# A change to a kernel

A Trainium2 kernel in Tile. Each change is traced through the code before it is run; then its result is given, and at the end why.

## The inputs

From the reference program:

~~~python
D_MODEL = 1024
BATCH = 1
SEQ = 1024
DEPTH = 1
N_META = 16
CHUNK = 64
META_PAD = CHUNK - N_META
HG_HEADS = 8
HG_DK = 128
HG_DV = 128
ML_HEADS = 4
ML_DK = 128
ML_DV = 256
CONV_W = 4
FG_BIAS_LO = 3.0
FG_BIAS_HI = 6.0
N_EXPERTS = 64
TOP_K = 8
N_GROUPS = 8
TOPK_GROUPS = 4
D_EXPERT = 256
ROUTED_SCALE = 2.5
MOE_BLOCK = 256
DN_ALPHA = (2.0 * DEPTH) ** 0.25
DN_BETA = (8.0 * DEPTH) ** -0.25
EPS = 1e-5
HG_KW = HG_HEADS * HG_DK
HG_VW = HG_HEADS * HG_DV
ML_KW = ML_HEADS * ML_DK
ML_VW = ML_HEADS * ML_DV
IN_SPLITS = (HG_KW, HG_KW, HG_VW, HG_VW, ML_KW, ML_KW, ML_VW, ML_VW, ML_HEADS, ML_HEADS, D_MODEL, D_MODEL)
IN_WIDTH = sum(IN_SPLITS)
kernel_name = 'hybrid_hgrn2_mlstm_moe_block'
_drawn_inputs = setup_inputs
def setup_inputs(seed: int = 0) -> dict:
    key = jax.random.key(seed)
    ks = jax.random.split(key, 27)
    nrm = lambda k, shp: jax.random.normal(k, shp, jnp.float32)
    L = DEPTH
    return {
        'x': nrm(ks[0], (BATCH, SEQ, D_MODEL)),
        'meta_tokens': nrm(ks[1], (N_META, D_MODEL)),
        'ln_emb_g': 1.0 + 0.02 * nrm(ks[2], (D_MODEL,)),
        'ln_emb_b': 0.02 * nrm(ks[3], (D_MODEL,)),
        'w_in': nrm(ks[4], (L, D_MODEL, IN_WIDTH)) * D_MODEL ** -0.5,
        'hg_lb_logits': 0.5 * nrm(ks[5], (DEPTH + 1, HG_KW)),
        'hg_norm_g': 1.0 + 0.02 * nrm(ks[6], (L, HG_VW)),
        'ml_conv_w': nrm(ks[7], (L, CONV_W, 2 * ML_KW)) * CONV_W ** -0.5,
        'ml_conv_b': 0.02 * nrm(ks[8], (L, 2 * ML_KW)),
        'ml_ig_bias': 0.1 * nrm(ks[9], (L, ML_HEADS)),
        'ml_fg_bias': jnp.linspace(FG_BIAS_LO, FG_BIAS_HI, ML_HEADS, dtype=jnp.float32)[None, :] + 0.1 * nrm(ks[10], (L, ML_HEADS)),
        'ml_norm_g': 1.0 + 0.02 * nrm(ks[11], (L, ML_VW)),
        'w_branch_a': nrm(ks[12], (L, HG_VW, D_MODEL)) * HG_VW ** -0.5 * DN_BETA,
        'w_branch_b': nrm(ks[13], (L, ML_VW, D_MODEL)) * ML_VW ** -0.5 * DN_BETA,
        'w_out': nrm(ks[14], (L, D_MODEL, D_MODEL)) * D_MODEL ** -0.5 * DN_BETA,
        'ln1_g': 1.0 + 0.02 * nrm(ks[15], (L, D_MODEL)),
        'ln1_b': 0.02 * nrm(ks[16], (L, D_MODEL)),
        'w_router': nrm(ks[17], (L, D_MODEL, N_EXPERTS)) * D_MODEL ** -0.5,
        'router_bias': 0.01 * nrm(ks[18], (L, N_EXPERTS)),
        'w_exp_gate': nrm(ks[19], (L, N_EXPERTS, D_MODEL, D_EXPERT)) * D_MODEL ** -0.5,
        'w_exp_up': nrm(ks[20], (L, N_EXPERTS, D_MODEL, D_EXPERT)) * D_MODEL ** -0.5,
        'w_exp_down': nrm(ks[21], (L, N_EXPERTS, D_EXPERT, D_MODEL)) * D_EXPERT ** -0.5 * DN_BETA,
        'w_sh_gate': nrm(ks[22], (L, D_MODEL, D_EXPERT)) * D_MODEL ** -0.5,
        'w_sh_up': nrm(ks[23], (L, D_MODEL, D_EXPERT)) * D_MODEL ** -0.5,
        'w_sh_down': nrm(ks[24], (L, D_EXPERT, D_MODEL)) * D_EXPERT ** -0.5 * DN_BETA,
        'ln2_g': 1.0 + 0.02 * nrm(ks[25], (L, D_MODEL)),
        'ln2_b': 0.02 * nrm(ks[26], (L, D_MODEL)),
    }
def setup_inputs(seed=0):
    import zlib
    import numpy as np
    out = dict(_drawn_inputs(seed))
    spreads = {}
    factors = {'hg_norm_g': 4.322,
     'ml_conv_b': 5.835,
     'ml_ig_bias': 64.0,
     'ml_norm_g': 4.747,
     'ln2_g': 7.889,
     'ln2_b': 7.871}
    for name, (base, spread) in spreads.items():
        noise = np.random.default_rng([zlib.crc32(name.encode()), seed]).standard_normal(out[name].shape)
        drawn = base * np.exp(spread * noise) if base else spread * noise
        out[name] = jnp.asarray(drawn.astype(out[name].dtype))
    for name, factor in factors.items():
        out[name] = (out[name] * factor).astype(out[name].dtype)
    return out
~~~

## The kernel

This version passes the check below. Parts that the changes do not touch are left out, as marked.

~~~python
import math
from contextlib import ExitStack
import numpy as np
import concourse.bass as bass
import concourse.tile as tile
from concourse import mybir
from concourse.masks import make_identity
F32 = mybir.dt.float32
F32R = mybir.dt.float32r
BF16 = mybir.dt.bfloat16
I32 = mybir.dt.int32
U8 = mybir.dt.uint8
AF = mybir.ActivationFunctionType
OP = mybir.AluOpType
PSUM = bass.MemoryType.PSUM
DRAM = bass.MemoryType.DRAM
P = 128
D = 1024
KT = 8
NM = 16
T = 1024
L = NM + T
NT = 8
# ... lines 24 to 65 left out
def block_kernel(tc, A, out):
# ... lines 67 to 93 left out
    def rsqrt(y, v, shape):
        for _ in rsqrt_steps(y, v, shape):
            pass
    def rsqrt_steps(y, v, shape):
# ... lines 98 to 107 left out
        for _ in range(3):
# ... lines 109 to 114 left out
    psum = pool("psum", 1, space=PSUM)
# ... lines 116 to 125 left out
    def layer_norm_stats(x, n):
        st = small.tile([P, 2, 6], F32, name="ln_st")
        for j in range(2):
            nc.vector.bn_stats(st[:n, j], x[:, j * 512:(j + 1) * 512])
        mv = small.tile([P, 2], F32, name="ln_mv")
        nc.vector.bn_aggr(mv[:n], st[:n])
        sc = small.tile([P, 3], F32, name="ln_sc")
        nc.vector.tensor_scalar(sc[:n, 2:3], mv[:n, 1:2], EPS, None, op0=OP.add)
        rsqrt(sc[:n, 0:1], sc[:n, 2:3], (n, 1))
        nc.vector.scalar_tensor_tensor(sc[:n, 1:2], mv[:n, 0:1], -1.0, sc[:n, 0:1], op0=OP.mult, op1=OP.mult)
        return sc
    def layer_norm(o, x, g, b, n, mul, add):
        sc = layer_norm_stats(x, n)
        nc.scalar.activation(o, x, AF.Identity, bias=sc[:n, 1:2], scale=sc[:n, 0:1])
        mul.tensor_mul(o, o, g[:n])
        add.tensor_add(o, o, b[:n])
    def transpose_split(dst_h, dst_l, src, n):
        for half in range(2):
            pt = psum.tile([P, 4, P], F32, name="tr", tag="tr", bufs=2)
# ... lines 145 to 147 left out
            hs = slice(half * 4, half * 4 + 4)
            nc.scalar.activation(dst_h[:, hs, :], pt[:, :, :n], AF.Copy)
# ... lines 150 to 152 left out
        pl, tag, bufs = raws[turn[0] % len(raws)]
# ... lines 154 to 156 left out
    def split_weights(src, ahead, take=None, on_pool=()):
        res = []
        take = take or (lambda j: [wpool.tile([P, 1024], F32R, name="w" + q, tag="w" + q, bufs=6) for q in "hl"])
        with tc.high_priority(ahead) if ahead else ExitStack():
            for j, v in enumerate(src):
# ... lines 162 to 165 left out
                nc.scalar.activation(h, raw, AF.Copy)
# ... lines 167 to 170 left out
    def load_slab(src, c0):
        pairs = split_weights([src[k * 256:(k + 1) * 256, c0:c0 + 512].rearrange("(k p) n -> p k n", p=P)
                               for k in range(KT // 2)], 3000)
        hs = [t[:, c:c + 512] for t, _ in pairs for c in (0, 512)]
        ls = [t[:, c:c + 512] for _, t in pairs for c in (0, 512)]
# ... lines 176 to 188 left out
    def proj_t(slab, j, t0, n):
        hs, ls = slab
        pm = psum.tile([P, 512], F32, name="mm", tag="mm", bufs=3)
        c = slice(j * P, (j + 1) * P)
# ... lines 193 to 196 left out
    def proj_n(slab, t0, n, between=lambda k: None):
        hs, ls = slab
        pm = psum.tile([P, 512], F32, name="mm", tag="mm", bufs=3)
# ... lines 200 to 207 left out
    def stage_tile():
        return stage.tile([P, 512], F32, name="st", tag="st", bufs=6)
    def copy_out(dst, c0):
        def emit(pm, t0, n):
            s = stage_tile()
            if n == NM:
                nc.scalar.activation(s[:n], pm[32:32 + n], AF.Copy)
                nc.vector.tensor_add(s[:n], pm[:n], s[:n])
            else:
                nc.scalar.activation(s[:n], pm, AF.Copy)
            nc.sync.dma_start(dst[t0:t0 + n, c0:c0 + 512], s[:n])
        return emit
    def embed(lnp):
# ... lines 221 to 230 left out
        def split_w(j):
            h, l = (wpool.tile([P, 1024], F32R, name="w" + q, tag="w" + q, bufs=6) for q in "hl")
            parts[j] = h, l
            nc.scalar.activation(h, raw[j], AF.Copy)
            (nc.gpsimd if j % 4 in SLAB_POOL else nc.vector).tensor_sub(l, raw[j], h.bitcast(F32))
        def slab_of(s):
            return [tuple(parts[4 * s + k // 2][q][:, k % 2 * 512:k % 2 * 512 + 512] for k in range(KT)) for q in range(2)]
# ... lines 238 to 247 left out
        def stats(i):
            x = xs[i]
            n = x.shape[0]
            st = small.tile([P, 2, 6], F32, name="ln_st")
            for j in range(2):
                nc.vector.bn_stats(st[:n, j], x[:, j * 512:(j + 1) * 512])
            mv = small.tile([P, 2], F32, name="ln_mv")
            nc.vector.bn_aggr(mv[:n], st[:n])
# ... lines 256 to 258 left out
        def root(i):
            mv, sc = stat[i]
            nc.vector.tensor_scalar(sc[:, 0:1], mv[:, 1:2], EPS, None, op0=OP.add)
            yield
            yield from rsqrt_steps(sc[:, 1:2], sc[:, 0:1], (xs[i].shape[0], 1))
        def scaled(i):
# ... lines 265 to 268 left out
            else:
                nc.scalar.activation(x, x, AF.Copy, scale=y)
# ... lines 271 to 274 left out
        def turn(i):
            n = xs[i].shape[0]
            for half in range(2):
                turned[i, half] = pt = psum.tile([P, 4, P], F32, name="tr", tag="tr", bufs=2)
# ... lines 279 to 281 left out
        def parts_of(i, half):
            n = xs[i].shape[0]
            t0 = 0 if i < 0 else NM + i * P
            hs = slice(half * 4, half * 4 + 4)
            pt = turned[i, half]
            nc.scalar.activation(hH[:, hs, t0:t0 + n], pt[:, :, :n], AF.Copy)
# ... lines 288 to 291 left out
        def among(big, steps):
            for f in big:
                f()
                for _ in range(LN_SPREAD):
                    next(steps, None)
            for _ in steps:
# ... lines 298 to 366 left out
    def f_slab(s):
        slab = load_slab(w_in, FA + s * 512)
        for j in range(4):
            f = s * 4 + j
            for t0, n in GROUPS:
                pm = proj_t(slab, j, t0, n)
                st = stage_tile()
                nc.scalar.activation(st[:, :n], pm, AF.Sigmoid)
                nc.scalar.activation(st[:, :n], st[:, :n], AF.Identity, bias=lb[:, f:f + 1], scale=om[:, f:f + 1])
                nc.sync.dma_start(fT[f * P:(f + 1) * P, t0:t0 + n], st[:, :n])
    def q_slab(s):
        slab = load_slab(w_in, QA + s * 512)
        for j in range(4):
            f = s * 4 + j
            for g in range(2):
                pm = proj_t(slab, j, NM + g * 512, 512)
                st = stage_tile()
                nc.scalar.activation(st, pm, AF.Copy)
                nc.sync.dma_start(qT[f * P:(f + 1) * P, g * 512:(g + 1) * 512], st)
    def gates_slab(s):
        slab = load_slab(w_in, GATES + s * 512)
        for j in range(4):
            f = s * 4 + j
            for g in range(2):
                pm = proj_t(slab, j, NM + g * 512, 512)
                st = stage_tile()
                nc.scalar.activation(st, pm, AF.Sigmoid)
                nc.sync.dma_start(sgT[f * P:(f + 1) * P, g * 512:(g + 1) * 512], st)
    def conv_slab(convp, is_k):
        slab = load_slab(w_in, KB if is_k else QB)
        scale = 1.0 if is_k else 128 ** -0.5
        for j in range(4):
# ... lines 399 to 402 left out
            for t0, n in GROUPS:
                pm = proj_t(slab, j, t0, n)
                nc.scalar.activation(raw[:, 3 + t0:3 + t0 + n], pm, AF.Copy)
# ... lines 406 to 424 left out
    def mlstm_gates(tmp):
# ... lines 426 to 439 left out
        for i in range(2):
            hi = gw[:, :, 32 * i:32 * i + 4]
            nc.scalar.activation(hi, raw[:, :, 4 * i:4 * i + 4], AF.Copy)
# ... lines 443 to 445 left out
        for t0, n in GROUPS:
            pm = psum.tile([P, 512], F32, name="mm", tag="mm", bufs=3)
# ... lines 448 to 450 left out
            for i, dst in ((0, igr), (1, xr)):
                q = slice(32 * i, 32 * i + 4)
                nc.scalar.activation(tr[q, t0:t0 + n], pm[64 + 32 * i:68 + 32 * i, :n], AF.Copy)
# ... lines 454 to 467 left out
        for q in (slice(0, 4), slice(32, 36)):
            nc.scalar.activation(sel2[q], eye.to_broadcast([4, 4, P]), AF.Copy)
        nc.vector.tensor_mul(diag[:, :, 0], mr[:, None, NM - 1::P].to_broadcast([4, 4, 9]), eye.to_broadcast([4, 4, 9]))
        nc.vector.tensor_mul(diag[:, :, 1], br[:, None, NM - 1::P].to_broadcast([4, 4, 9]), eye.to_broadcast([4, 4, 9]))
        nc.scalar.activation(br2[0:4], br, AF.Copy)
        nc.vector.tensor_sub(br2[32:36], br, br2[0:4].bitcast(F32))
        pt = psum.tile([P, 4, P], F32, name="tr", tag="tr", bufs=2).rearrange("p a b -> p (a b)")
# ... lines 475 to 481 left out
        pe = psum.tile([P, 4, P], F32, name="tr", tag="tr", bufs=2).rearrange("p a b -> p (a b)")
# ... lines 483 to 493 left out
    def ps_sc():
        return psum.tile([P, 512], F32, name="sc", tag="sc", bufs=2)
    def ps_tr():
        return psum.tile([P, 4, P], F32, name="tr", tag="tr", bufs=2)
    def ps_o():
        return psum.tile([P, 512], F32, name="po", tag="po", bufs=1)
    def rt(shape, tag, bufs=1, dt=F32):
# ... lines 501 to 503 left out
    def mlstm_head(h, vaug):
        k = rt([P, L], "a0")
        q = rt([P, 8, P], "a1")
        nc.sync.dma_start(k, kbT[h * P:(h + 1) * P, :])
        nc.sync.dma_start(q.rearrange("p c t -> p (c t)"), qbT[h * P:(h + 1) * P, :])
        va, vm = vaug
        hs = slice(h * 256, h * 256 + 256)
        nc.sync.dma_start(va[:, :, 0:256], tok(vB[NM:L, hs]))
        nc.sync.dma_start(vm[:, 0:256], vB[0:NM, hs])
        og = rt([P, 8, 256], "og")
        nc.sync.dma_start(og, tok(oB[:, hs]))
        dd = rt([P, 8, P], "a2")
        wq = rt([P, 8, P], "a3")
        for g in range(2):
            rb = ps_sc()
            nc.tensor.matmul(rb, sel2[:, h, :], br2[:, NM + g * 512:NM + (g + 1) * 512], start=True, stop=True)
            rb = rb.rearrange("p (c t) -> p c t", t=P)
            nc.vector.tensor_add(dd[:, 4 * g:4 * g + 4], rb, cmask[:, None, :].to_broadcast([P, 4, P]))
            for i in range(4):
                c = 4 * g + i
                nc.scalar.activation(wq[:, c], rb[:, i], AF.Exp, bias=ends[:, h, 0, c:c + 1])
                nc.scalar.activation(dd[:, c], dd[:, c], AF.Exp, bias=colt[:, c + 1, 0, h:h + 1])
        for g in range(2):
            sc = ps_sc()
            for i in range(4):
                c = 4 * g + i
                nc.tensor.matmul(sc[:, i * P:(i + 1) * P], k[:, NM + c * P:NM + (c + 1) * P], q[:, c],
                                 start=True, stop=True)
            nc.vector.tensor_mul(dd[:, 4 * g:4 * g + 4], sc.rearrange("p (c t) -> p c t", t=P), dd[:, 4 * g:4 * g + 4])
        nc.vector.tensor_mul(wq, wq, q)
        kn = rt([P, 8, P], "a5")
        pt = ps_tr()
        nc.tensor.transpose(pt[:NM, 0], k[:, 0:NM], ident)
        knm = rt([NM, P], "knm")
        nc.scalar.activation(knm, pt[:NM, 0], AF.Copy, scale=ws[:NM, 0, h:h + 1])
        for g in range(2):
            pt = ps_tr()
            for i in range(4):
                c = 4 * g + i
                if c == 7:
                    continue
                nc.tensor.transpose(pt[:, i], k[:, NM + c * P:NM + (c + 1) * P], ident)
                nc.scalar.activation(kn[:, c], pt[:, i], AF.Copy, scale=ws[:, c + 1, h:h + 1])
        hn = rt([P, 8, 257], "hn")
        cst = None
        for c in range(9):
            if c:
                po = ps_o()[:, :257]
                nc.tensor.matmul(po, dd[:, c - 1], va[:, c - 1], start=True, stop=False)
                nc.tensor.matmul(po, wq[:, c - 1], cst, start=False, stop=True)
                nc.scalar.activation(hn[:, c - 1], po, AF.Copy)
            if c < 8:
                pu = ps_tr().rearrange("p a b -> p (a b)")[:, :257]
                if c == 0:
                    nc.tensor.matmul(pu, knm, vm, start=True, stop=True)
                else:
                    nc.tensor.matmul(pu, kn[:, c - 1], va[:, c - 1], start=True, stop=True)
                nst = rt([P, 257], "cst", 2)
                if c == 0:
                    nc.vector.tensor_copy(nst, pu)
                else:
                    nc.vector.scalar_tensor_tensor(nst, cst, dec[:, h, c - 1:c], pu, op0=OP.mult, op1=OP.add)
                cst = nst
        sm = rt([P, 6, 8], "sm", 2)
        mv = rt([P, 8, 2], "mv", 2)
        for c in range(8):
            bs = small.tile([P, 6], F32, name="bs")
            nc.vector.bn_stats(bs, hn[:, c, 0:256])
            nc.vector.bn_aggr(mv[:, c], bs)
        nc.vector.scalar_tensor_tensor(sm[:, 0], hn[:, :, 256], -1.0, hn[:, :, 256], op0=OP.mult, op1=OP.max)
        nc.vector.tensor_max(sm[:, 0], sm[:, 0], enm[:, :, h])
        nc.vector.reciprocal(sm[:, 1], sm[:, 0])
        nc.vector.tensor_mul(sm[:, 2], sm[:, 1], sm[:, 1])
        nc.vector.tensor_mul(sm[:, 2], sm[:, 2], mv[:, :, 1])
        nc.vector.tensor_scalar(sm[:, 2], sm[:, 2], EPS, None, op0=OP.add)
        rsqrt(sm[:, 3], sm[:, 2], (P, 8))
        nc.vector.tensor_mul(sm[:, 4], sm[:, 3], sm[:, 1])
        nc.vector.scalar_tensor_tensor(sm[:, 5], mv[:, :, 0], -1.0, sm[:, 4], op0=OP.mult, op1=OP.mult)
        for c in range(8):
            nc.scalar.activation(hn[:, c, 0:256], hn[:, c, 0:256], AF.Identity, bias=sm[:, 5, c:c + 1],
# ... lines 584 to 590 stand in the diff
        q = qx[:, :, 0:P]
        nc.sync.dma_start(f, fT[hp, :])
        nc.sync.dma_start(q, qT[hp, :].rearrange("p (c t) -> p c t", t=P))
        v = rt([P, 8, P], "v")
        vm = rt([NM, P], "vm")
        g = rt([P, 8, P], "g")
        nc.sync.dma_start(v, tok(vA[NM:L, hp]))
        nc.sync.dma_start(vm, vA[0:NM, hp])
        nc.sync.dma_start(g, tok(gA[:, hp]))
        k = rt([P, L], "a2")
        nc.vector.tensor_scalar(k, f, -1.0, 1.0, op0=OP.mult, op1=OP.add)
        km = rt([P, NM], "km")
        nc.vector.memset(km[:, NM - 1:NM], 1.0)
        nc.vector.tensor_tensor_scan(km[:, NM - 2::-1], f[:, NM - 1:0:-1], zero[:, :NM - 1], 1.0, op0=OP.mult, op1=OP.add)
        nc.vector.tensor_mul(km, km, k[:, 0:NM])
        pre = f[:, NM:L].rearrange("p (c t) -> p c t", t=P)
        kx = k[:, NM:L].rearrange("p (c t) -> p c t", t=P)
# ... lines 608 to 617 stand in the diff
            B = 1 << lv
            N = 512 // B
            def sp(t):
                r = t.rearrange("p c (n w b) -> p (c n) w b", w=2, b=B)
                return r[:, :, 0, :], r[:, :, 1, :]
            p0, p1 = sp(pre)
            s0, s1 = sp(suf)
            if lv == 0:
                nc.gpsimd.tensor_copy(s0, p1)
                nc.gpsimd.memset(s1, 1.0)
                nc.vector.tensor_mul(p1, p1, p0[:, :, B - 1:B].to_broadcast([P, N, B]))
                continue
            qp = rt([P, N, B], "qp", 2)
            odd = [r.rearrange("p c (n w b) -> p c n w b", w=2, b=B)[:, :, :, 1] for r in (q, pre)]
# ... lines 632 to 638 stand in the diff
                if lv == 6:
                    spans = ((0, 64, 0, 64),)
# ... lines 641 to 649 stand in the diff
                                          sc.rearrange("p (n b) -> p n b", b=B))
            else:
                scc = sc.rearrange("p (c t) -> p c t", t=64)
                if lv == 5:
# ... lines 654 to 660 stand in the diff
            else:
                nc.vector.tensor_mul(s0, s0, p1[:, :, B - 1:B].to_broadcast([P, N, B]))
            nc.vector.tensor_mul(p1, p1, p0[:, :, B - 1:B].to_broadcast([P, N, B]))
        nc.vector.tensor_mul(q, q, pre)
        pt = ps_tr()
        nc.tensor.transpose(pt[:NM, 0], km, ident)
        knm = rt([NM, P], "knm")
        nc.scalar.activation(knm, pt[:NM, 0], AF.Copy)
        kn = rt([P, 8, P], "a5")
        for gg in range(2):
            n = 4 if gg == 0 else 3
            pt = ps_tr()
            for i in range(n):
                nc.tensor.transpose(pt[:, i], suf[:, 4 * gg + i], ident)
            nc.scalar.activation(kn[:, 4 * gg:4 * gg + n], pt[:, :n], AF.Copy)
        sts = rt([P, 8, P], "a2")
        pt = ps_tr()
        nc.tensor.matmul(pt[:, 0], knm, vm, start=True, stop=True)
        nc.vector.tensor_copy(sts[:, 0], pt[:, 0])
        for gg in range(2):
            n = 4 if gg == 0 else 3
            pt = ps_tr()
            for i in range(n):
                c = 4 * gg + i
                nc.tensor.matmul(pt[:, i], kn[:, c], v[:, c], start=True, stop=True)
            for i in range(n):
                c = 4 * gg + i
                nc.vector.scalar_tensor_tensor(sts[:, c + 1], sts[:, c], pre[:, c, P - 1:P], pt[:, i],
                                               op0=OP.mult, op1=OP.add)
        sq = rt([P, P], "sq", 2)
        ss = rt([P, 3, 8], "ss", 2)
        for gg in range(2):
            po = ps_tr() if gg else ps_o().rearrange("p (c t) -> p c t", t=P)
            s4 = slice(4 * gg, 4 * gg + 4)
            for i in range(4):
                c = 4 * gg + i
                nc.tensor.matmul(po[:, i], st[:, c], v[:, c], start=True, stop=False)
                nc.tensor.matmul(po[:, i], q[:, c], sts[:, c], start=False, stop=True)
            for i in range(4):
                nc.scalar.activation(sq, po[:, i], AF.Square, accum_out=ss[:, 0, 4 * gg + i:4 * gg + i + 1])
            nc.vector.tensor_scalar(ss[:, 1, s4], ss[:, 0, s4], 1.0 / P, EPS, op0=OP.mult, op1=OP.add)
            rsqrt(ss[:, 2, s4], ss[:, 1, s4], (P, 4))
            for i in range(4):
                c = 4 * gg + i
                nc.vector.scalar_tensor_tensor(g[:, c], po[:, i], ss[:, 2, c:c + 1], g[:, c], op0=OP.mult, op1=OP.mult)
        nc.sync.dma_start(tok(yA[:, hp]), g)
    with tc.tile_pool(name="tmp", bufs=1) as tmp:
        with tc.high_priority(-GATE_LATER) if GATE_LATER else ExitStack():
            mlstm_gates(tmp)
    with tc.tile_pool(name="reca", bufs=1) as rec:
        zero = rec.tile([P, NM], F32, name="zero")
        kss = [rec.tile([P, 8, P], F32, name=f"kss{i}") for i in range(2)]
# ... lines 713 to 718 stand in the diff
            nc.gpsimd.tensor_copy(lmask[:, lv].rearrange("p (c t) -> p c t", t=64),
                                  lm[:, lv:lv + 1].to_broadcast([P, 8, 64]))
        nc.gpsimd.tensor_copy(lmask[:, 5].rearrange("p (c t) -> p c t", t=P),
                              ident[:, None, :].to_broadcast([P, 4, P]))
        for s in range(2):
            if s:
                natural_slab(IA + s * 512, copy_out(vA, s * 512), True)
            natural_slab(GA + s * 512, gate_out(gA, s * 512, A["hg_norm_g"], True), False, None if s else slab_ga)
# ... lines 727 to 733 stand in the diff
    with tc.tile_pool(name="convp", bufs=1) as convp:
        conv_slab(convp, False)
        conv_slab(convp, True)
    with tc.tile_pool(name="recb", bufs=1) as rec:
        vaug = rec.tile([P, 8, 257], F32, name="vaug"), rec.tile([NM, 257], F32, name="vaugm")
        for v in vaug:
            nc.gpsimd.memset(v[..., 256:257], 1.0)
        for h in range(4):
            mlstm_head(h, vaug)
        for s in range(4):
            gates_slab(s)
    mix.close()
    h1 = dram.tile([T + 2 * P, D], F32, name="h1")
    acc = dram.tile([T + 2 * P, D], F32, name="acc")
    route = pool("route", 1)
    st = route.tile([P, NT, 2, 64], F32, name="st2")
    selb = route.tile([P, NT, 2, 64], BF16, name="selb")
    pos2 = selb.rearrange("p i a e -> p (i a e)").rearrange("p (e i j) -> p e i j", i=NT, j=2)
    bm = pool("bm", 1)
    br_stack = ExitStack()
    def bpool(name, bufs):
        return br_stack.enter_context(tc.tile_pool(name=name, bufs=bufs))
    bp = bpool("bp", 1)
    bn = bpool("bn", 1)
    bz = bpool("bz", 1)
    by = bpool("by", 1)
    def halves_of(q, dt=F32R):
        return [bm.tile([P, 4, 512], dt, name=f"m{q}{i}", tag=f"m{q}{i}") for i in range(2)]
    mh, ml = halves_of("h"), halves_of("l")
    part = bp.tile([P, KT, 512], F32, name="part", tag="part")
    wr = bp.tile([P, KT, P], F32R, name="wr")
    later = tc.high_priority(-LATER)
    later.__enter__()
    rawr = bz.tile([P, 512], F32, name="sg", tag="sg", bufs=2).rearrange("p (k e) -> p k e", e=64)
    nc.sync.dma_start(rawr, A["w_router"].rearrange("(k p) e -> p k e", p=P))
    nc.scalar.activation(wr[:, :, 0:64], rawr, AF.Copy)
    nc.vector.tensor_sub(wr[:, :, 64:128], rawr, wr[:, :, 0:64].bitcast(F32))
    zrow = bn.tile([P, D], F32, name="z", tag="z", bufs=4)
    nc.gpsimd.memset(zrow, 0.0)
    for i in range(2):
        nc.sync.dma_start(h1[T + i * P:T + i * P + P, :], zrow)
        nc.sync.dma_start(acc[T + i * P:T + i * P + P, :], zrow)
    g_ln1 = row_bcast(bp, A["ln1_g"], "g_ln1")
    b_ln1 = row_bcast(bp, A["ln1_b"], "b_ln1")
    rb = row_bcast(bp, A["router_bias"], "rb", 64)
    one64 = bp.tile([P, 64], F32, name="one64")
    nc.vector.memset(one64, 1.0)
    pw = st.rearrange("p i a e -> p i (a e)")
    aux = route.tile([P, NT, 64, 6], BF16, name="aux")
    eid = route.tile([1, 64], I32, name="eid")
    iota1 = route.tile([P, 256], BF16, name="iota1")
    trash = route.tile([P, 2], F32, name="trash")
    consts = route.tile([P, 204], F32, name="rconsts")
    nc.sync.dma_start(consts, A["rconsts"][:, 384:588])
    ones = route.tile([P, P], BF16, name="ones")
    nc.vector.memset(ones, 1.0)
    tri = route.tile([P, P], BF16, name="tri")
    wide = bn.tile([P, D], F32, name="z", tag="z", bufs=4)
    nc.sync.dma_start(wide[:, 0:384], A["rconsts"][:, 0:384])
    nc.vector.tensor_copy(tri, wide[:, 0:P])
    nc.vector.tensor_copy(iota1, wide[:, P:P + 256])
    nc.vector.tensor_copy(trash[:, 0:1], consts[:, 0:1])
    nc.vector.tensor_scalar(trash[:, 1:2], consts[:, 0:1], float(P), None, op0=OP.add)
    iota64 = consts[:, 1:65]
    revk = consts[:, 65:129]
    ecol = consts[:, 129:130]
    kcol = consts[:, 130:131]
    pcolc = consts[:, 131:132]
    icol = consts[:, 132:140]
    caps = consts[:, 140:204]
    ccol = route.tile([P, 1], F32, name="ccol")
    perm = route.tile([P, P], F32, name="perm")
    nc.vector.memset(perm, 0.0)
    nc.vector.tensor_copy(aux[:, :, :, 0], icol[:, :, None].to_broadcast([P, NT, 64]))
    nc.vector.tensor_copy(aux[:, :, :, 1], pcolc[:, :, None].to_broadcast([P, NT, 64]))
    nc.vector.memset(aux[:, :, :, 2], 1.0)
    later.__exit__(None, None, None)
    def routing(scratch):
        pp = ps_sc().rearrange("p (i e) -> p i e", e=64)
        for i in range(NT):
# ... lines 814 to 816 left out
        nc.vector.tensor_mul(st[:, :, 0], pp, selb[:, :, 0])
# ... lines 818 to 831 left out
        for j in range(2):
            js = slice(j * 64, j * 64 + 64)
# ... lines 834 to 839 left out
        for g in range(2):
            pt = ps_tr()
            for j in range(4):
                nc.tensor.transpose(pt[:, j], st[:, 4 * g + j].rearrange("p a e -> p (a e)"), ident)
            stt = scratch[:, g].rearrange("p (j e) -> p j e", e=P)
            nc.scalar.activation(stt, pt, AF.Copy)
            stts.append(stt)
        yield
        for g in range(2):
            ps = ps_sc().rearrange("p (j e) -> p j e", e=P)
# ... lines 850 to 853 left out
        nc.scalar.activation(aux[:, :, :, 3], pw[:, :, 64:128], AF.Copy)
        nc.scalar.activation(pos2[:, :, :, 0].rearrange("p e i -> p i e"), pw[:, :, 0:64], AF.Copy)
        nc.vector.tensor_sub(rest, pw[:, :, 64:128], aux[:, :, :, 3])
        nc.vector.tensor_copy(pos2[:, :, :, 1], pos2[:, :, :, 0])
        nc.scalar.activation(aux[:, :, :, 4], rest, AF.Copy)
        nc.vector.tensor_sub(rest, rest, aux[:, :, :, 4])
        nc.scalar.activation(aux[:, :, :, 5], rest, AF.Copy)
# ... lines 861 to 865 left out
    class Turned:
# ... lines 867 to 874 left out
        def turn(self, k):
# ... lines 876 to 888 left out
            nc.scalar.activation(h, pt, AF.Copy)
# ... lines 890 to 892 left out
    def branch(hf, b, yt, part, mh, ml, between):
        w = A["w_branch_a"] if b == 0 else A["w_branch_b"]
        ts = slice(hf * 512, (hf + 1) * 512)
        for s in range(2):
            wh, wl = load_slab(w, s * 512)
            for j in range(4):
                d = s * 4 + j
                c = slice(j * P, (j + 1) * P)
                sg = bz.tile([P, 512], F32, name="sg", tag="sg", bufs=2)
                nc.sync.dma_start(sg, sgT[b * D + d * P:b * D + (d + 1) * P, ts])
                pm = psum.tile([P, 512], F32, name="mm", tag="mm", bufs=3)
# ... lines 904 to 908 left out
                else:
# ... lines 910 to 912 left out
                    nc.scalar.activation(h, part[:, d], AF.Copy)
                    nc.vector.tensor_sub(l, part[:, d], h.bitcast(F32))
    def output(hf, mh, ml, zs, between):
        for s in range(2):
            wh, wl = load_slab(A["w_out"], s * 512)
            cs = slice(s * 512, (s + 1) * 512)
            for i in range(4):
# ... lines 920 to 922 left out
                pm = psum.tile([P, 512], F32, name="mm", tag="mm", bufs=3)
                tt = slice(i * P, (i + 1) * P)
# ... lines 925 to 928 left out
    class Tokens:
# ... lines 930 to 942 left out
        def turn(self, room=None):
            self.xh, self.xl = [], []
            for half in range(2):
# ... lines 946 to 953 left out
                nc.scalar.activation(h, pt, AF.Copy)
# ... lines 955 to 957 left out
        def scores(self):
# ... lines 959 to 963 left out
            nc.scalar.activation(t, pr[:, 64:128], AF.Copy)
# ... lines 965 to 967 left out
        def gate_up(self, ks=range(KT)):
            hs, ls = shared
            if 0 in ks:
                self.pg = psum.tile([P, 512], F32, name="mm", tag="mm", bufs=3)
            for k in ks:
                c = slice((k % 2) * 512, (k % 2) * 512 + 512)
                mm3(self.pg, self.xh[k], self.xl[k], hs[k // 2][:, c], ls[k // 2][:, c], k == 0, k == KT - 1)
            if KT - 1 in ks:
# ... lines 976 to 979 left out
        def turn_a(self):
            pt = psum.tile([P, 4, P], F32, name="mm", tag="mm", bufs=3)
# ... lines 982 to 985 left out
            nc.scalar.activation(self.ah, pt[:, 0:2], AF.Copy)
            nc.vector.tensor_sub(self.al, pt[:, 0:2], self.ah.bitcast(F32))
        def down(self):
            hs, ls = shared
            for half in range(2):
                py = psum.tile([P, 512], F32, name="sc", tag="sc", bufs=2)
                c = slice(half * 512, half * 512 + 512)
# ... lines 993 to 996 left out
    def top(vals, w, n):
        m8, gt, eq, ct = (bn.tile([P, 8 if q == 0 else w], F32, name=f"top{w}_{q}") for q in range(4))
# ... lines 999 to 1009 left out
    def choose(i, score):
# ... lines 1011 to 1023 left out
        w = st[:, i, 1]
# ... lines 1025 to 1029 left out
    def z_tiles():
        return [bn.tile([P, D], F32, name="z", tag="z", bufs=4) for _ in range(4)]
    def nothing(*_):
# ... lines 1033 to 1085 left out
    shared = [h for h, _ in pairs], [l for _, l in pairs]
# ... lines 1087 to 1150 left out
    with tc.high_priority(1000):
        for _ in steps:
# ... lines 1153 to 1172 left out
    def hl_take(j):
# ... lines 1174 to 1178 left out
        pl, tag, bufs = (wpool, "w", 6) if n < 6 else (ew, "e", 1)
        return tuple(pl.tile([P, 1024], F32R, name=tag + q, tag=tag + q, bufs=bufs) for q in "hl")
    def load_expert(src, ahead=0):
        pairs = split_weights([src[:, j * 1024:(j + 1) * 1024] for j in range(6)], ahead,
                              hl_take, POOL_SPLITS)
        return [h for h, _ in pairs], [l for _, l in pairs]
# ... lines 1185 to 1187 left out
    class Block:
        turn = 0
        def __init__(self, n, idx, wc, before=None):
# ... lines 1191 to 1208 left out
        def gate_up(self, w, ks):
            n = self.n
            if 0 in ks:
                self.w = w
                self.pg = psum.tile([P, 512], F32, name="mm", tag="mm", bufs=3)
            hs, ls = self.w()
            pg = self.pg
            for k in ks:
                c = slice((k % 2) * 512, (k % 2) * 512 + 512)
# ... lines 1218 to 1222 left out
        def act(self):
            n, pg = self.n, self.pg
            if self.packed:
                t = mo.tile([64, 512], F32, name="pk", tag="pk", bufs=2)[:n]
                nc.scalar.activation(t, pg[64:64 + n], AF.Copy)
# ... lines 1228 to 1232 left out
        def turn_a(self):
            n = self.n
            pt = psum.tile([P, 4, P], F32, name="mm", tag="mm", bufs=3)
# ... lines 1236 to 1244 left out
            nc.scalar.activation(self.ah, pt[:, 0:2, :n], AF.Copy)
            nc.vector.tensor_sub(self.al, pt[:, 0:2, :n], self.ah.bitcast(F32))
        def down(self):
# ... lines 1248 to 1250 left out
            for half in range(2):
                py = psum.tile([P, 512], F32, name="sc", tag="sc", bufs=2)
                c = slice(half * 512, half * 512 + 512)
# ... lines 1254 to 1260 left out
                if self.packed:
                    nc.scalar.activation(yh, py[64:64 + n], AF.Copy)
                    nc.vector.tensor_add(yh, py[:n], yh)
                else:
                    nc.scalar.activation(yh, py[:n], AF.Copy)
# ... lines 1266 to 1321 left out
    def split_piece(q):
# ... lines 1323 to 1325 left out
        nc.scalar.activation(h, raw, AF.Copy)
# ... lines 1327 to 1495 left out
    def act_sums(i):
        nc.scalar.activation(dump, zs[i], AF.Copy, accum_out=sm[i][:, 0:1])
        nc.scalar.mul(sm[i][:, 1:2], sm[i][:, 0:1], -1.0 / D)
        nc.scalar.activation(dump, zs[i], AF.Square, bias=sm[i][:, 1:2], accum_out=sm[i][:, 2:3])
    def root(g):
# ... lines 1501 to 1516 left out
        for _ in range(3):
# ... lines 1518 to 1531 left out
    def finish(i):
        if i in ADD_DVE:
            nc.vector.scalar_tensor_tensor(zs[i], zs[i], factor[i], b_ln2, op0=OP.mult, op1=OP.add)
        else:
            nc.scalar.activation(zs[i], zs[i], AF.Copy, scale=factor[i])
# ... lines 1537 to 1541 left out
    with tc.manual_schedule(engines={mybir.EngineType.DVE, mybir.EngineType.Activation, mybir.EngineType.Pool}):
        for kind, i in TAIL:
# ... lines 1544 to 1549 left out
            else:
                steps = [root(i)] if i else []
                for f in kind:
                    f_, j = f[0], int(f[1])
                    (sums if f_ == "S" else centred)(j)
                    for _ in range(SPREAD):
                        for st_ in steps:
                            next(st_, None)
                for st_ in steps:
                    for _ in st_:
# ... lines 1560 to 1576 left out
def level_masks():
    m = np.zeros((P, 6, 64), np.float32)
    s = np.arange(P)[:, None]
    for lv in range(5):
        B = 1 << lv
        t = np.array([t for t in range(P) if (t // B) % 2])[None, :]
        m[:, lv] = (s // B) % 2 == 0
        m[:, lv] *= s // B + 1 == t // B
# ... lines 1585 to 1634 left out
~~~

## The check

Each version is built for the chip and then run in the instruction-level simulator with its race detector on. The run must end, and the outputs must be finite and agree with the reference within bounds. A version can fail by a data race, a semaphore race, a deadlock, NaN or inf, wrong values, a read of memory that it has not written, or a refusal by the build. The simulator fills memory that was never written with NaN and refuses most reads of bytes that still belong to an earlier tile. Tile gives a tile its slot at its first write; tiles of one tag take their slots in the order in which the code first writes them, while other ready work may be reordered; a deadlock over slots is found when the kernel is built. The race detector takes semaphore waits and drains, with what follows from them, as order. Queue order serves between TensorE's matmuls and transposes, except in the row-tile case below; on another engine it does not order a compute instruction's write after an earlier compute instruction's read, whatever the distance. It also counts as data races, when nothing orders them, two engines on one PSUM bank and 32-partition quadrant, reads included; two matmuls from different row tiles of one tiling mode into one bank and quadrant; and two Pool instructions in which different Q7 cores both read or both write the same 16 partitions, the cores being counted from each operand's start partition. A wait on an engine's compute instruction covers its earlier compute instructions. Most reads of SBUF or PSUM bytes last written under another tensor's name are refused, padding included.

## Change 1, to the kernel above

~~~diff
--- before.py
+++ after.py
@@ -584,7 +584,7 @@
                                  scale=sm[:, 4, c:c + 1])
         nc.vector.tensor_mul(og, hn[:, :, 0:256], og)
         nc.sync.dma_start(tok(yB[:, hs]), og)
-    def hgrn_head(h, kss, st, zero):
+    def hgrn_head(h, kss, st, zero, scs):
         hp = slice(h * P, (h + 1) * P)
         f = rt([P, L], "a0")
         qx = rt([P, 8, 192], "a1")
@@ -608,10 +608,14 @@
         suf = rt([P, 8, P], "a3")
         nc.vector.tensor_mul(qx[:, :, P:], q[:, :, 1::2], pre[:, :, 1::2])
         for gg in range(4):
-            sc = ps_sc()[:, 0:384].rearrange("p (c t) -> p c t", t=192)
+            sc = scs[gg % 2][:, 0:384].rearrange("p (c t) -> p c t", t=192)
             cs = slice(2 * gg, 2 * gg + 2)
             for i in range(2):
-                nc.tensor.matmul(sc[:, i], kx[:, 2 * gg + i], qx[:, 2 * gg + i], start=True, stop=True)
+                c = 2 * gg + i
+                for a, b in ((0, 32), (P, 16)):
+                    for w in range(4):
+                        r, u = slice(32 * w, 32 * w + 32), slice(a + b * w, a + b * w + b)
+                        nc.tensor.matmul(sc[r, i, u], kx[:, c, r], qx[:, c, u], start=True, stop=True)
             nc.vector.copy_predicated(st[:, cs], lmask[:, 5, 0:256].rearrange("p (c t) -> p c t", t=P), sc[:, :, 0:P])
             nc.vector.copy_predicated(st[:, cs, 1::2], lmask[:, 0, 0:128].rearrange("p (c t) -> p c t", t=64), sc[:, :, P:])
         for lv in range(7):
@@ -632,7 +636,7 @@
             (nc.gpsimd if lv in QP_POOL else nc.vector).tensor_mul(qp.rearrange("p (c n) b -> p c n b", c=8), *odd)
             ks = kss[lv % 2]
             nc.vector.tensor_mul(sp(ks)[0], sp(kx)[0], s0)
-            sc = ps_sc()
+            sc = scs[lv % 2]
             qpf = qp.rearrange("p n b -> p (n b)")
             for c in range(8):
                 t64 = c * 64
@@ -641,9 +645,10 @@
                 elif lv == 5:
                     spans = ((0, 32, 0, 32), (64, 96, 32, 64))
                 else:
-                    spans = ((0, P, 0, 64),)
+                    spans = tuple((32 * w, 32 * w + 32, 16 * w, 16 * w + 16) for w in range(4))
                 for a, b, u, v_ in spans:
-                    nc.tensor.matmul(sc[a:b, t64 + u:t64 + v_], ks[:, c, a:b], qpf[:, t64 + u:t64 + v_],
+                    o = 64 if lv == 6 and c % 2 else 0
+                    nc.tensor.matmul(sc[a + o:b + o, t64 + u:t64 + v_], ks[:, c, a:b], qpf[:, t64 + u:t64 + v_],
                                      start=True, stop=True)
             if lv < 5:
                 nc.vector.copy_predicated(sp(st)[1], lmask[:, lv].rearrange("p (n b) -> p n b", b=B),
@@ -654,7 +659,8 @@
                     nc.scalar.activation(st[0:32, :, 32:64], scc[0:32, :, 0:32], AF.Copy)
                     nc.scalar.activation(st[64:96, :, 96:128], scc[64:96, :, 32:64], AF.Copy)
                 else:
-                    nc.scalar.activation(st[0:64, :, 64:128], scc[0:64], AF.Copy)
+                    for j in range(2):
+                        nc.scalar.activation(st[0:64, j::2, 64:128], scc[64 * j:64 * j + 64, j::2], AF.Copy)
             if lv == 6:
                 nc.vector.tensor_mul(s1, s1, sp(kx)[1])
                 nc.vector.tensor_mul(s0, sp(ks)[0], p1[:, :, B - 1:B].to_broadcast([P, N, B]))
@@ -713,6 +719,9 @@
         sts_ = [rec.tile([P, 8, P], F32, name=f"st{i}") for i in range(1)]
         for t in kss + sts_ + [zero]:
             nc.gpsimd.memset(t, 0.0)
+        scs = [ps_sc() for _ in range(2)]
+        for t in scs:
+            nc.vector.memset(t, 0.0)
         lm = stage_tile()[:, 0:384].rearrange("p (v t) -> p v t", t=64)
         nc.sync.dma_start(lm, A["lmask"])
         for lv in range(5):
@@ -727,7 +736,7 @@
             f_slab(s)
             q_slab(s)
             for h in range(4):
-                hgrn_head(4 * s + h, kss, sts_[0], zero)
+                hgrn_head(4 * s + h, kss, sts_[0], zero, scs)
         for s in range(2):
             natural_slab(VB + s * 512, copy_out(vB, s * 512), True)
             natural_slab(OB + s * 512, gate_out(oB, s * 512, A["ml_norm_g"], False), False)
~~~

### Trace

1. The hunks in order.
- Hunk 1: `hgrn_head` gains the argument `scs`.
- Hunk 2: in the `gg` loop, `sc` becomes `scs[gg % 2]`. One matmul of [128, 192] per chunk becomes eight matmuls of 32 partitions by 32 or 16 columns.
- Hunk 3: in the level loop, `sc` becomes `scs[lv % 2]`.
- Hunk 4: levels 1 to 4 get four spans of 32 partitions by 16 columns. Level 6 sends odd `c` to partitions 64 to 127.
- Hunk 5: the level 6 evacuation becomes two ScalarE copies, on `j::2`.
- Hunk 6: two tiles of tag `"sc"` (PSUM, `bufs=2`) are made once and zeroed by `nc.vector.memset`.
- Hunk 7: the call passes `scs`.

2. Slots of tag `"sc"`. The two memsets take both slots, one bank each (512 fp32 = 2 KiB). Does another `"sc"` tile get its first write before the last reader of `scs`? Between the heads run `natural_slab`, `f_slab` and `q_slab`. `proj_t` and `proj_n` take tag `"mm"`. Within a head, `ps_tr()` takes `"tr"` and `ps_o()` takes `"po"`. The body of `natural_slab` and part of `mlstm_gates` are left out. The printed `mlstm_gates` lines take `"mm"` and `"tr"`, and that function precedes `scs` in the code. The next printed `ps_sc()` is `rb` in `mlstm_head`, after head 7. It waits for the release of `scs[0]`, whose last reader is the level 6 copy of head 7. That copy needs nothing from `mlstm_head`, so no cycle forms. The bank total stays 3 + 2 + 2 + 1 = 8.

3. The `gg` matmuls, by hand for `gg = 0, i = 0, c = 0`. With `(a, b) = (0, 32)`, `w = 0` gives `r = 0:32, u = 0:32`, and `w = 3` gives `r = 96:128, u = 96:128`. With `(128, 16)`, `w = 0` gives `u = 128:144`, and `w = 3` gives `u = 176:192`. The last trip, `gg = 3, i = 1, c = 7`, writes `scs[1]` columns 192 to 383. All lie inside `[:, 0:384]`. `kx[:, c, r]` is [128, 32] and `qx[:, c, u]` is [128, 32] or [128, 16]. The outputs are [32, 32] and [32, 16], so the shapes agree.

4. Legality of those matmuls. Both operands span all 128 partitions, so every matmul has row position 0, and two row tiles never meet in a bank. The Trainium skill, page "TensorE: Matmul & The Clock Gate", gives tile positions at 0/32/64/96, with the column taken from the output's start partition, and it measures a 4×4 packing that uses all four columns. Its warning about quadrant 3 belongs to the `xbus_sel` table, a field that the page says left the matmul instruction on trn2. Start 96 is therefore legal by that page. The same page states that matmuls start and end in program order.

5. Does `start=True` on each small matmul spoil a neighbour? The Trainium skill, page "PSUM — Partial Sum Buffer", says the flag clears written-bits, not data, over the bank and the quadrants written. Each matmul here is a whole group with `start=True, stop=True` and overwrites its own elements. Nothing accumulates in `scs`, so the neighbours' data stay. The memset writes fp32, a 4-byte dtype, from VectorE, which has PSUM write access.

6. Do the masks select only elements that are computed? `lmask[:, 5]` is `ident`, so the first `copy_predicated` takes element (s, s). It lies in block `w = s // 32`, which is written. For level `lv`, `level_masks` lists the 64 odd-block values of `t` and selects `s // B + 1 == t // B` with `s // B` even.
- Level 0: column j is `t = 2j + 1` and `s = 2j`. For `s` in `32w:32w+32`, j lies in `16w:16w+16`, which matches `u = 128 + 16w`.
- Level 1 (`B = 2`): `s = 96` pairs with `t = 98, 99`, columns 48 and 49, inside span `(96, 128, 48, 64)`.
- Level 4 (`B = 16`): `s = 32..47` pairs with `t = 48..63`, columns 16 to 31, inside span `(32, 64, 16, 32)`.
In general a pair of blocks is `2B <= 32` wide and aligned, so it stays within one group of 32, and each group holds 16 odd-block columns. `qpf` has 64 columns per chunk in the same order, at `t64 = c * 64`. The selected values equal the old ones.

7. Reads of the unselected elements. `copy_predicated` reads the whole of `sc[:, :, 0:P]`, `sc[:, :, P:]` and, for `lv < 5`, all 512 columns on 128 partitions. The first read is head 0, `gg = 0`, on `scs[0]`. Off-diagonal blocks there were written by `nc.vector.memset(t, 0.0)` under the same tile. Columns 384 to 511 are first read at level 1 (`scs[1]`) and level 2 (`scs[0]`), and the memset covers them too. Level 0 leaves by `continue` before `sc` is touched. Later trips find old finite scores there, and the zero mask discards them.

8. Level 5 is unchanged in its spans and has `o = 0`. Its copies read `scc[0:32, :, 0:32]` and `scc[64:96, :, 32:64]`, exactly what its matmuls wrote into `scs[1]`.

9. Level 6 on `scs[0]`. `c = 0` writes partitions 0:64, columns 0:64. `c = 1` writes partitions 64:128, columns 64:128, from `ks[:, 1, 0:64]`. `c = 7` writes partitions 64:128, columns 448:512. The copy with `j = 0` reads `scc[0:64, 0::2]`, chunks 0, 2, 4, 6. The copy with `j = 1` reads `scc[64:128, 1::2]`, chunks 1, 3, 5, 7, into `st[0:64, 1::2, 64:128]`. Both sides are [64, 4, 64], and each chunk lands where it did before. Is a ScalarE copy from PSUM partition 64 to SBUF partition 0 legal? Each operand takes its partitions from its own dim 0, both starts are quadrant starts, and 64 partitions from 64 end at 127. The expert block holds the identical form in `nc.scalar.activation(t, pg[64:64 + n], AF.Copy)`. The two copies write disjoint chunks of `st`.

10. Ordering on reuse. The slot release between uses is gone. In its place stand tracked accesses to one tile. `scs[0]` goes through `gg = 0, 2`, levels 2, 4, 6, and `scs[1]` through `gg = 1, 3`, levels 1, 3, 5. A matmul at `gg = 2` may share a bank with the VectorE read of `gg = 0`. Tile orders a write after an earlier read and serialises any two engines on one bank within a tensor. Can a VectorE read and a ScalarE read meet? The level 4 read on VectorE precedes the level 6 matmuls, which precede the ScalarE copies. The next head's `gg = 0` matmuls follow those copies, and its VectorE reads follow the matmuls. No `tile_critical` or manual schedule surrounds the printed lines.

11. Weighing. No fault follows from the printed lines. The riskiest new access is the full-tile `copy_predicated` read of a bank that the matmuls now fill only in part. It is closed by `nc.vector.memset(t, 0.0)` on both `scs` tiles, with the masks of step 6 picking only computed elements. The residual risks are the outputs at partition 96 and the left-out slab code of step 2. The version should build, run to its end and agree with the reference.

Verdict before the run: it passes the check (chance of passing: 77 in 100).

### Result

The version passed the check. It also gave the right result on a Trainium2 chip.

## Why change 1 passed

A near version read memory that it had not written, or went out of bounds:

~~~text
RuntimeError: Attempt to read data for psum tensor sc_1842 (id: 63) accessed memory that's potentially conflicting with
  - sc_950 (line 723, 
~~~

From that version to this one:

~~~diff
--- before.py
+++ after.py
@@ -585,5 +585,5 @@
         nc.vector.tensor_mul(og, hn[:, :, 0:256], og)
         nc.sync.dma_start(tok(yB[:, hs]), og)
-    def hgrn_head(h, kss, st, zero):
+    def hgrn_head(h, kss, st, zero, scs):
         hp = slice(h * P, (h + 1) * P)
         f = rt([P, L], "a0")
@@ -609,5 +609,5 @@
         nc.vector.tensor_mul(qx[:, :, P:], q[:, :, 1::2], pre[:, :, 1::2])
         for gg in range(4):
-            sc = ps_sc()[:, 0:384].rearrange("p (c t) -> p c t", t=192)
+            sc = scs[gg % 2][:, 0:384].rearrange("p (c t) -> p c t", t=192)
             cs = slice(2 * gg, 2 * gg + 2)
             for i in range(2):
@@ -637,5 +637,5 @@
             ks = kss[lv % 2]
             nc.vector.tensor_mul(sp(ks)[0], sp(kx)[0], s0)
-            sc = ps_sc()
+            sc = scs[lv % 2]
             qpf = qp.rearrange("p n b -> p (n b)")
             for c in range(8):
@@ -720,6 +720,7 @@
         for t in kss + sts_ + [zero]:
             nc.gpsimd.memset(t, 0.0)
-        for _ in range(2):
-            nc.vector.memset(psum.tile([P, 512], F32, name="sc", tag="sc", bufs=2), 0.0)
+        scs = [ps_sc() for _ in range(2)]
+        for t in scs:
+            nc.vector.memset(t, 0.0)
         lm = stage_tile()[:, 0:384].rearrange("p (v t) -> p v t", t=64)
         nc.sync.dma_start(lm, A["lmask"])
@@ -736,5 +737,5 @@
             q_slab(s)
             for h in range(4):
-                hgrn_head(4 * s + h, kss, sts_[0], zero)
+                hgrn_head(4 * s + h, kss, sts_[0], zero, scs)
         for s in range(2):
             natural_slab(VB + s * 512, copy_out(vB, s * 512), True)
~~~

The riskiest accesses are the `copy_predicated` reads of `sc[:, :, 0:P]`, `sc[:, :, P:]` and, at levels 1 to 4, the whole bank. The new matmuls write only the diagonal blocks: per chunk in the `gg` loop, 4 × 32 × (32 + 16) = 6144 of 128 × 192 = 24576 elements, a quarter. Before the change, full-width matmuls wrote every element read.

The deciding rule is the checker's, and the message shows it: bytes last written under another tile's name may as a rule not be read by `copy_predicated`, masked or not. `scs = [ps_sc() for _ in range(2)]` with `nc.vector.memset(t, 0.0)` zeroes two tiles, and `scs[gg % 2]` and `scs[lv % 2]` keep reading those same tiles.

The near version zeroed two throwaway `"sc"` tiles, then took a fresh `ps_sc()` on every trip that makes scores (level 0 makes none). The fresh tile inherits the slot but owns only what its matmuls write. In the message, `sc_950` is a memset tile, since by the hunk's line numbers line 723 of the near version is its `nc.vector.memset(psum.tile(...), 0.0)`; `sc_1842` is likely such a fresh tile read by `copy_predicated`. On a chip the masks would likely discard those bytes (not run).

Values hold because each masked pair spans `2B <= 32` aligned positions, inside one computed block.

The trace in hindsight. Step 7 decided it: the off-diagonal blocks were written by the memset "under the same tile", which is what the near version lacked. Step 6 closed the values; its columns 48, 49 and 16 to 31 recount correctly. One sentence is too wide: step 10 says that no manual schedule surrounds the printed lines, but `with tc.manual_schedule(` does stand in the printed tail; it does not surround the `scs` lines, so the conclusion holds. 

Step 2 rested on left-out lines (`natural_slab`, part of `mlstm_gates`), and its claim that `rb` waits on `scs[0]` was a guess about slot choice, since `scs[1]` is last read earlier, at level 5. The build settles that no slot deadlock forms. The chip run settles, for these inputs, the outputs at partition 96 of step 4 and the partition 64 to 0 copy of step 9.

To carry over. When matmuls are narrowed to fill only part of a PSUM tile that a masked copy still reads whole, check that the remaining bytes are written under the very tile object that is read. Zeroing an earlier tile of the same tag does not count for a new tile in that slot.
